# A change to a kernel

A Trainium2 kernel in raw Bass. Each change is traced through the code before it is run; then its result is given, and at the end why.

## The inputs

From the reference program:

~~~python
D_MODEL = 1024
BATCH = 1
SEQ = 2048
DEPTH = 2
DEC_BATCH = 1
DEC_SEQ = 64
PAST_LEN = 2048
CHUNK = 64
HEAD_DIM = 64
QBLK = 128
BRANCH_W = D_MODEL // 2
H_A = BRANCH_W // HEAD_DIM
A_BACK_CHUNKS = 8
A_WINDOW = A_BACK_CHUNKS * CHUNK
A_REL_CLIP = 128
H_B = BRANCH_W // HEAD_DIM
FORGET_BIAS_INIT = 4.0
H_C = BRANCH_W // HEAD_DIM
KV_C = max(1, H_C // 4)
C_WINDOW = 128
C_BACK_CHUNKS = C_WINDOW // CHUNK
H_D = BRANCH_W // HEAD_DIM
H_IDX = 4
D_IDX = 64
TOPK_MAX = 256
NUM_BUCKETS = 32
T5_MAX_DISTANCE = 128
NORM_EPS = 1e-6
NEG_INF = -1e30
N_AB = DEPTH - DEPTH // 2
N_CD = DEPTH // 2
D_A = H_A * HEAD_DIM
D_B = H_B * HEAD_DIM
D_C = H_C * HEAD_DIM
D_D = H_D * HEAD_DIM
D_MIX = D_A + D_B
AB_SIZES = (D_A, D_A, D_A, D_A, D_B, D_B, D_B, D_B, H_B)
CD_SIZES = (D_C, KV_C * HEAD_DIM, KV_C * HEAD_DIM, D_C, D_D, HEAD_DIM, HEAD_DIM, H_IDX * D_IDX, D_IDX, H_IDX, D_D)
P_AB = sum(AB_SIZES)
P_CD = sum(CD_SIZES)
kernel_name = 'hybrid_chunk_stream_encoder_step'
~~~

The reference program's inputs, by name, type and shape:

~~~text
x_prompt: float32 [1, 2048, 1024]
x_sample: float32 [1, 64, 1024]
cache_a_k: float32 [1, 1, 512, 8, 64]
cache_a_v: float32 [1, 1, 512, 8, 64]
cache_b_k: float32 [1, 1, 2048, 8, 64]
cache_b_v: float32 [1, 1, 2048, 8, 64]
cache_b_logf: float32 [1, 1, 2048, 8]
cache_c_k: float32 [1, 1, 128, 2, 64]
cache_c_v: float32 [1, 1, 128, 2, 64]
cache_d_k: float32 [1, 1, 2048, 64]
cache_d_v: float32 [1, 1, 2048, 64]
cache_d_idx: float32 [1, 1, 2048, 64]
norm_g: float32 [2, 1024]
w_in_ab: float32 [1, 1024, 4104]
b_forget: float32 [1, 8]
a_rel_table: float32 [1, 257, 8]
w_out_ab: float32 [1, 1024, 1024]
w_in_cd: float32 [1, 1024, 2756]
sinks_c: float32 [1, 8]
w_out_cd: float32 [1, 1024, 1024]
t5_table: float32 [32, 16]
final_g: float32 [1024]
~~~

## The kernel

This version passes the check below. Parts that the changes do not touch are left out, as marked.

~~~python
import numpy as np
import concourse.bass as bass
from concourse import mybir
from contextlib import ExitStack
F32 = mybir.dt.float32
BF16 = mybir.dt.bfloat16
F32R = mybir.dt.float32r
I32 = mybir.dt.int32
ALU = mybir.AluOpType
ACT = mybir.ActivationFunctionType
AX = mybir.AxisListType
P = 128
D = 1024
KT = D // P
SEQ = 2048
NB = SEQ // P + 1
LAST = NB - 1
ROWS = NB * P
HD = 64
PAIR = 2 * HD
HALF = D // 2
BANK = 512
CHUNK_TILES = BANK // P
TOPK = 256
NIDX = 4
RC = -(-ROWS // BANK)
TUNITS = HALF // P * RC
VW_W = 2 * HD + HD + NIDX
KC_U, KD_U, QI_U = 0, RC, 2 * RC
QG2_UNITS = 2 * TUNITS + 2 * NB
# ... lines 31 to 35 left out
SEL_BLOCKS = [*range(FIRST_SEL + 1, NB - N_SIGN + 1), FIRST_SEL, *range(NB - N_SIGN + 1, NB)]
NSEL = len(SEL_BLOCKS)
# ... lines 38 to 51 left out
def allocate(nc, stack, prefix):
# ... lines 53 to 57 left out
    def sb(name, shape, dt=F32):
        return stack.enter_context(nc.sbuf_tensor(f"{prefix}_{name}", shape, dt))
    def ps(name, shape=(P, BANK), dt=F32):
        return stack.enter_context(nc.psum_tensor(f"{prefix}_{name}", list(shape), dt))
    def sem(name):
        sems.append(nc.alloc_semaphore(f"{prefix}_{name}"))
        return sems[-1]
    return sb, ps, sem
class BiasTiles:
    def __init__(self, nc, d, sb, ps, sem):
        self.nc, self.d = nc, d
        H = self.H = 8
        LA, LT = 768, 384
# ... lines 71 to 79 stand in the diff
        self.mask = sb("mask", [P, 5 * P])
        self.bank = [ps(f"bank{k}") for k in range(4)]
        self.loaded, self.lines, self.rel, self.stored, self.flipped, self.kept, self.out = (sem(n) for n in (
            "b_loaded", "b_lines", "b_relative", "b_stored", "b_flipped", "b_kept", "b_out"))
        self.backs = [sem(f"b_back_in{k}") for k in range(3)]
        self.pieces = [(k, h, c, min(w, c + BANK)) for k, w in enumerate(widths) for h in range(H)
                       for c in range(0, w, BANK)]
        self.ends = [max(n for n, x in enumerate(self.pieces) if x[0] == k) + 1 for k in range(3)]
    def load(self, sp):
        d = self.d
        sp.dma_start(self.rev[:], d.a_rev).then_inc(self.loaded, 16)
        sp.dma_start(self.t5[:], d.t5_t).then_inc(self.loaded, 16)
        sp.dma_start(self.mask[:], d.mask_a).then_inc(self.loaded, 16)
        sp.dma_start(self.flip[:], d.flip).then_inc(self.loaded, 16)
# ... lines 94 to 103 stand in the diff
                sp.dma_start(self.tile[k][:, h, :],
                             bass.AP(line.tensor, (first + h) * length, [[1, P], [1, self.widths[k]]])
                             ).then_inc(self.backs[k], 16)
        for k, dst in enumerate((d.bias_a, d.bias_c, d.bias_d)):
            sp.wait_ge(self.kept, self.ends[k])
            sp.dma_start(dst.rearrange("h p n -> p h n"), self.tile[k][:]).then_inc(self.out, 16)
        sp.wait_ge(self.out, 48)
    def reverse(self, pe, n):
        k, h, c0, c1 = self.pieces[n]
        if n == 0:
            pe.wait_ge(self.loaded, 64)
        if n == 0 or self.pieces[n - 1][0] != k:
            pe.wait_ge(self.backs[k], 16 * self.H)
        if n >= 4:
            pe.wait_ge(self.kept, n - 3)
        self.nc.tensor.matmul(self.bank[n % 4][:, 0:c1 - c0], self.flip[:], self.tile[k][:, h, c0:c1],
                              start=True, stop=True).then_inc(self.flipped, 1)
    def draw(self, dve):
        nc, H, line_t, t5 = self.nc, self.H, self.line_t, self.t5
        dve.wait_ge(self.loaded, 64)
        nc.vector.tensor_copy(self.line_a[:, 0:512], self.rev[:, 0:1].broadcast_to([H, 512])).then_inc(self.lines, 1)
        nc.vector.tensor_copy(self.line_a[:, 512:768], self.rev[:, 1:257]).then_inc(self.lines, 1)
        for lo, hi, bucket in self.d.t5_runs:
# ... lines 127 to 133 stand in the diff
        dst, src = self.tile[k][:, h, c0:c1], self.bank[n % 4][:, 0:c1 - c0]
        by_tile = lambda ap: ap.rearrange("p (t c) -> p t c", c=P)
        if k == 0:
            self.nc.vector.tensor_tensor(dst, src, self.mask[:, c0:c1], ALU.add).then_inc(self.kept, 1)
        elif k == 1:
            self.nc.vector.tensor_tensor(by_tile(dst), by_tile(src), by_tile(self.mask[:])[:, 0:5:4, :], ALU.add
                                         ).then_inc(self.kept, 1)
        else:
            self.nc.vector.tensor_copy(dst, src).then_inc(self.kept, 1)
# ... lines 143 to 151 stand in the diff
        var = sb("var", [P, NB])
        expo = sb("expo", [P, 1])
        rstd = sb("rstd", [P, NB])
        g = sb("g", [P, KT])
        ident = sb("ident", [P, P])
        pT = [ps(f"pT{k}") for k in range(4)]
        consts, squared, varied, rooted, scaled, fixed, turned, kept, rounded, split = (sem(n) for n in (
            "consts", "squared", "varied", "rooted", "scaled", "fixed", "turned", "kept", "rounded", "split"))
        xin = [sem(f"xin{k}") for k in range(NX)]
        G = KT // CHUNK_TILES
        FIRST, EACH = 8, 4
        pieces_behind = lambda b: range(min((b - FIRST) * EACH, len(tiles.pieces)) if b >= FIRST else 0,
                                        min((b - FIRST + 1) * EACH, len(tiles.pieces)) if b >= FIRST else 0)
        assert pieces_behind(NB - 1).stop == len(tiles.pieces)
        with nc.Block() as block:
            @block.sync
            def _(sp):
                tiles.load(sp)
                sp.dma_start(g[:], d.g1).then_inc(consts, 16)
                sp.dma_start(ident[:], d.ident).then_inc(consts, 16)
                tiles.move(sp)
            @block.scalar
            def _(act):
                def load(b):
                    if b >= NX:
                        act.wait_ge(turned, (b - NX + 1) * G)
                    act.dma_start(x[b % NX][:], d.x[b * P:(b + 1) * P, :]).then_inc(xin[b % NX], 16)
                for b in range(NX):
                    load(b)
                def square(b):
                    act.wait_ge(xin[b % NX], 16 * (b // NX + 1))
                    if b >= 1:
# ... lines 184 to 207 stand in the diff
                for b in range(NB):
                    pe.wait_ge(scaled, b + 1)
                    for q in range(G):
                        u = b * G + q
                        if u >= 4:
                            pe.wait_ge(kept, u - 3)
                        for k in range(CHUNK_TILES):
                            f = (q * CHUNK_TILES + k) * P
                            last = nc.tensor.transpose(pT[u % 4][:, k * P:(k + 1) * P], x[b % NX][:, f:f + P], ident[:])
                        last.then_inc(turned, 1)
                    for n in pieces_behind(b):
                        tiles.reverse(pe, n)
            @block.vector
            def _(dve):
                def variance(b):
# ... lines 223 to 233 stand in the diff
                for b in range(NB):
                    if b + 1 < NB:
                        variance(b + 1)
                    if b >= 2:
                        dve.wait_ge(split, b - 1)
                    for q in range(G):
                        u = b * G + q
                        dve.wait_ge(turned, u + 1)
                        ks = slice(q * CHUNK_TILES, (q + 1) * CHUNK_TILES)
                        nc.vector.tensor_tensor(h[b % 2][:, ks, :],
# ... lines 244 to 254 stand in the diff
    return [(0, b) for b in range(NB)]
def project(nc, sems, hT, W, pA, stage, passes, groups, w_view, dests):
    w_in, w_free, mm, ev, stored, passed_sp = sems
    units = [(j, n, c, r) for j, (kind, _) in enumerate(groups) for n, (c, r) in enumerate(group_units(kind))]
    NU = len(units)
    ring = Ring(NU, len(pA))
    turns = len(groups) // 2
    def load(sp):
        with sp.Fori(0, passes) as i:
            for j, (kind, w) in enumerate(groups):
                sp.wait_ge(w_free[j % 2], i * turns + j // 2 + 1)
                sp.sem_inc(passed_sp, 1)
                sp.dma_start(W[j % 2][:, :, 0:w], w_view(i, j)).then_inc(w_in[j % 2], 16)
    def multiply(pe):
        for k in range(2):
            pe.sem_inc(w_free[k], 1)
        with pe.Fori(0, passes) as i:
            for u, (j, n, c, r) in enumerate(units):
# ... lines 273 to 276 left out
                pe.wait_ge(ev[s], ring.before(i, u) + 1)
                for k in range(KT):
                    if kind == "T":
                        w = min(BANK, ROWS - r * BANK)
                        last = nc.tensor.matmul(pA[s][:, 0:w], W[j % 2][:, k, c * P:(c + 1) * P],
                                                hT[:, k, r * BANK:r * BANK + w], start=(k == 0), stop=(k == KT - 1))
                    else:
                        last = nc.tensor.matmul(pA[s][:, 0:w], hT[:, k, r * P:(r + 1) * P],
# ... lines 285 to 289 left out
    def evacuate(eng, mine, scalar):
        for s in mine:
            eng.sem_inc(ev[s], 1)
        if scalar:
            for s in range(2):
                eng.sem_inc(stored[s], 16)
        with eng.Fori(0, passes) as i:
            for u, (j, n, c, r) in enumerate(units):
                w = BANK if groups[j][0] == "T" else groups[j][1]
                s = ring.slot(u)
                if s in mine:
                    eng.wait_ge(mm, i * NU + u + 1)
                    eng.wait_ge(stored[s], ring.before(i, u) * 16 + 16)
                    if scalar:
                        nc.scalar.activation(stage[s][:, 0:w], pA[s][:, 0:w], ACT.Copy).then_inc(ev[s], 1)
                    else:
                        nc.vector.tensor_copy(stage[s][:, 0:w], pA[s][:, 0:w]).then_inc(ev[s], 1)
                if scalar:
                    eng.wait_ge(ev[s], ring.through(i, u) + 1)
                    eng.dma_start(dests[j](i, n), stage[s][:, 0:w]).then_inc(stored[s], 16)
        if scalar:
            for s in range(2):
                eng.wait_ge(stored[s], passes * ring.per_pass[s] * 16 + 16)
    return load, multiply, evacuate
def project_semaphores(sem, banks=2):
    return ([sem(f"w_in{j}") for j in range(2)], [sem(f"w_free{j}") for j in range(2)],
            sem("products"), [sem(f"staged{s}") for s in range(banks)], [sem(f"stored{s}") for s in range(2)],
            sem("passed_sp"))
def project_ab(nc, d, h_hi, h_lo):
    GW = BANK // 2
    PASSES, GROUPS = 2, 4 * HALF // GW
    with ExitStack() as st:
        sb, ps, sem = allocate(nc, st, "ab")
# ... lines 323 to 325 left out
        stage = [sb(f"stage{s}", [P, BANK]) for s in range(2)]
# ... lines 327 to 333 left out
        pA = [ps(f"pA{s}") for s in range(2)]
# ... lines 335 to 337 left out
        raw_in, rounded, split, mm, passed_sp, passed_dve = (sem(n) for n in (
# ... lines 339 to 341 left out
        ev = [sem(f"staged{s}") for s in range(2)]
        stored = [sem(f"stored{s}") for s in range(2)]
        chunks = [(c, min(BANK, ROWS - c)) for c in range(0, ROWS, BANK)]
        units = []
        for j in range(GROUPS):
            mine = [(c, r) for c in range(GW // P) for r in range(RC)] if j < GROUPS // 2 else [(0, b) for b in range(NB)]
# ... lines 348 to 352 left out
        def dest(i, j, n):
            kind, half = j // 2, j % 2
            if kind < 2:
                return (d.q1, d.k1)[kind][bass.ds(i, 1), half * (GW // P * RC) + n].rearrange("g p c -> (g p) c")
# ... lines 357 to 365 left out
        def round_group(act, i, j):
            act.wait_ge(raw_in, i * (GROUPS * 16) + j * 16 + 16)
            act.wait_ge(w_free[j % 2], i * turns + j // 2 + 1)
            nc.scalar.activation(W_hi[j % 2][:], raw[:], ACT.Copy).then_inc(rounded, 1)
        def split_group(dve, i, j):
            dve.wait_ge(raw_in, i * (GROUPS * 16) + j * 16 + 16)
            dve.wait_ge(rounded, i * GROUPS + j + 1)
            nc.vector.tensor_tensor(W_lo[j % 2][:], raw[:], W_hi[j % 2][:].bitcast(F32), ALU.subtract).then_inc(split, 1)
        def evacuate(eng, mine, scalar, prepare):
            for s in mine:
                eng.sem_inc(ev[s], 1)
            if scalar:
                for s in range(2):
                    eng.sem_inc(stored[s], 16)
            prepare(eng, 0, 0)
            with eng.Fori(0, PASSES) as i:
                for u, (j, n, c, r) in enumerate(units):
                    w = BANK if j < GROUPS // 2 else GW
                    s = ring.slot(u)
                    if s in mine:
                        eng.wait_ge(mm, i * NU + u + 1)
                        eng.wait_ge(stored[s], ring.before(i, u) * 16 + 16)
                        if scalar:
                            nc.scalar.activation(stage[s][:, 0:w], pA[s][:, 0:w], ACT.Copy).then_inc(ev[s], 1)
                        else:
                            nc.vector.tensor_copy(stage[s][:, 0:w], pA[s][:, 0:w]).then_inc(ev[s], 1)
                    if scalar:
                        eng.wait_ge(ev[s], ring.through(i, u) + 1)
                        eng.dma_start(dest(i, j, n), stage[s][:, 0:w]).then_inc(stored[s], 16)
                    if n == PREFETCH:
                        prepare(eng, i + (j + 1) // GROUPS, (j + 1) % GROUPS)
            if scalar:
                for s in range(2):
                    eng.wait_ge(stored[s], PASSES * ring.per_pass[s] * 16 + 16)
        with nc.Block() as block:
            @block.sync
            def _(sp):
# ... lines 403 to 405 left out
                def load(at, i, j):
                    if not isinstance(at, int) or at > 0:
                        sp.wait_ge(split, at)
                        sp.sem_inc(passed_sp, 1)
                    src = d.w_ab[bass.ds(i * GROUPS + j, 1)].rearrange("g (k p) c -> p (g k) c", p=P)
                    sp.dma_start(raw[:], src).then_inc(raw_in, 16)
                load(0, 0, 0)
                load(1, 0, 1)
# ... lines 414 to 418 left out
                for j in range(2, GROUPS):
                    load(j, 0, j)
                with sp.Fori(1, PASSES) as i:
                    for j in range(GROUPS):
                        load(i * GROUPS + j, i, j)
                load(PASSES * GROUPS, 0, 0)
                sp.wait_ge(fst, 48)
            @block.gpsimd
            def _(pool):
                pool.wait_ge(fst, 48)
                pool.wait_ge(fsum, 2)
                for x, line in enumerate((az, seq_s)):
# ... lines 431 to 434 left out
                    nc.gpsimd.tensor_tensor(line[:], line[:], z[:], ALU.subtract).then_inc(nf_split, 1)
# ... lines 436 to 440 left out
            def _(pe):
# ... lines 442 to 444 left out
                for n, (c, w) in enumerate(chunks):
                    if n >= 2:
                        pe.wait_ge(fz, n - 1)
                    products(pF[n % 2][0:8, 0:w], lambda k: (wf_hi[:, k, :], wf_lo[:, k, :]),
                             lambda k: (h_hi[:, k, c:c + w], h_lo[:, k, c:c + w])).then_inc(fmm, 1)
                with pe.Fori(0, PASSES) as i:
                    for u, (j, n, c, r) in enumerate(units):
                        s = ring.slot(u)
                        if n == 0:
                            pe.wait_ge(split, i * GROUPS + j + 1)
                        pe.wait_ge(ev[s], ring.before(i, u) + 1)
                        if j < GROUPS // 2:
                            w = min(BANK, ROWS - r * BANK)
                            cols, rows = slice(c * P, (c + 1) * P), slice(r * BANK, r * BANK + w)
                            last = products(pA[s][:, 0:w], lambda k: (W_hi[j % 2][:, k, cols], W_lo[j % 2][:, k, cols]),
                                            lambda k: (h_hi[:, k, rows], h_lo[:, k, rows]))
                        else:
                            rows = slice(r * P, (r + 1) * P)
                            last = products(pA[s][:, 0:GW], lambda k: (h_hi[:, k, rows], h_lo[:, k, rows]),
# ... lines 464 to 469 left out
            def _(act):
                act.wait_ge(small, 48)
                nc.scalar.activation(wf_hi[:], wf[:], ACT.Copy).then_inc(wf_split, 1)
                round_group(act, 0, 0)
                act.wait_ge(chain, 1)
                nc.scalar.activation(az[:], az[:], ACT.Exp, scale=-1.0).then_inc(exped, 1)
# ... lines 476 to 479 left out
            def _(dve):
# ... lines 481 to 483 left out
                nc.vector.tensor_tensor(wf_lo[:], wf[:], wf_hi[:].bitcast(F32), ALU.subtract).then_inc(wf_split, 1)
# ... lines 485 to 489 left out
                nc.vector.scalar_tensor_tensor(az[:], z[:], -1.0, z[:], ALU.mult, ALU.max).then_inc(chain, 1)
                dve.wait_ge(lned, 1)
                nc.vector.scalar_tensor_tensor(z[:], z[:], 0.0, az[:], ALU.min, ALU.subtract).then_inc(gated, 1)
                dve.wait_ge(gated, 1)
                nc.vector.tensor_copy(seq_s[:, SEQ:ROWS], z[:, SEQ:ROWS]).then_inc(chain, 1)
                nc.vector.tensor_tensor_scan(az[:], zero[:].broadcast_to([8, ROWS]), z[:], 0.0,
                                             ALU.add, ALU.subtract).then_inc(fsum, 1)
                dve.wait_ge(chain, 2)
                nc.vector.tensor_tensor_scan(seq_s[:], zero[:].broadcast_to([8, ROWS]), seq_s[:], 0.0,
                                             ALU.add, ALU.subtract).then_inc(fsum, 1)
# ... lines 500 to 592 left out
def attention_by_keys(nc, d, caches, q_src, k_src, v_src, ck_src, cv_src, out_dst):
# ... lines 594 to 600 left out
    with ExitStack() as st:
        sb, ps, sem = allocate(nc, st, "attAB")
# ... lines 603 to 689 left out
        def round_item(act, h, n):
# ... lines 691 to 694 left out
            hi, w, scale = ((k_a, ROWS, 1.0), (q_a, ROWS, HD ** -0.5), (c_a, n_cache[h] * P, 1.0))[n]
            nc.scalar.activation(hi[j][:, 0:w], raw[m % 2][:, 0:w], ACT.Copy, scale=scale).then_inc(rounded, 1)
        def split_queries(dve, h):
            j, m = h % 2, ITEMS * h + 1
            dve.wait_ge(rounded, m + 1)
            nc.vector.tensor_scalar(q_b[j][0:FORGET, :], q_a[j][0:FORGET, :].bitcast(F32), only_q[0:FORGET, 0:1], None,
                                    ALU.mult).then_inc(copied, 1)
            dve.wait_ge(copied, h + 1)
            nc.vector.scalar_tensor_tensor(q_a[j][HD:P, :], raw[m % 2][HD:P, 0:ROWS], HD ** -0.5,
                                           q_a[j][HD:P, :].bitcast(F32), ALU.mult, ALU.subtract).then_inc(q_split, 1)
        def split_keys(pool, h, n):
            j, m = h % 2, ITEMS * h + n
            pool.wait_ge(rounded, m + 1)
# ... lines 708 to 721 left out
        with nc.Block() as block:
# ... lines 723 to 758 left out
            def _(pe):
# ... lines 760 to 765 left out
                def maximum(m):
# ... lines 767 to 780 left out
                    rows = slice(b * P, (b + 1) * P)
# ... lines 782 to 887 left out
            def _(act):
# ... lines 889 to 895 left out
                def keep_row(u):
# ... lines 897 to 900 left out
                    nc.scalar.activation(q_b[h % 2][SHIFT:FORGET, blocks[0] * P:blocks[0] * P + w],
                                         p_s[g % 3][SHIFT:FORGET, 0:w], ACT.Copy).then_inc(row_kept, 1)
                def keep(u):
# ... lines 904 to 907 left out
                    nc.scalar.activation(o_t[u % 2][:, 0:w], p_o[u % 2][0:VW, 0:w], ACT.Copy).then_inc(o_kept, 1)
# ... lines 909 to 922 left out
            def _(dve):
# ... lines 924 to 941 left out
                def negate(u):
# ... lines 943 to 953 left out
                    nc.vector.tensor_tensor(lo, nm[u % 2][:, 0:n, :], hi.bitcast(F32), ALU.subtract).then_inc(shifted, 1)
# ... lines 955 to 999 left out
                for tile, w in ((k_b, ROWS), (c_b, WIDEST * P)):
                    for j in pair:
                        nc.vector.tensor_scalar(tile[j][HD:AUX, :], tile[j][HD:AUX, :].bitcast(F32), shown[HD:AUX, 0:1], None,
                                                ALU.mult).then_inc(fixed, 1)
# ... lines 1004 to 1074 left out
        turns = lambda b: range(-(-self.tiles[b] // CHUNK_TILES)) if kind == "D" else range(0)
# ... lines 1076 to 1118 left out
def attention_by_blocks(nc, d, kind, q_first, key_srcs, out_dst):
# ... lines 1120 to 1127 left out
    with ExitStack() as st:
        sb, ps, sem = allocate(nc, st, "att" + kind)
# ... lines 1130 to 1232 left out
        with nc.Block() as block:
            @block.sync
            def _(sp):
                sp.dma_start(ident[:], d.ident).then_inc(consts, 16)
                sp.dma_start(bias[:], (d.bias_c if kind == "C" else d.bias_d).rearrange("h p n -> p h n")).then_inc(consts, 16)
                if kind == "C":
                    sp.dma_start(sink[:], d.sinks.broadcast_to([P, HEADS])).then_inc(consts, 16)
# ... lines 1240 to 1450 left out
            def _(act):
                def round_keys(m):
# ... lines 1453 to 1455 left out
                    nc.scalar.activation(hi[g][:], raw[m % 2][:, 0:w], ACT.Copy).then_inc(key_rounded, 1)
                def round_queries(b):
# ... lines 1458 to 1460 left out
                    nc.scalar.activation(q_a[b % NQ][:], q_raw[b % NRAW][:], ACT.Copy, scale=HD ** -0.5).then_inc(q_rounded, 1)
                def keep_mask(b, k):
# ... lines 1463 to 1468 left out
                    nc.scalar.activation(msk_t[b % 2][:, k * BANK:k * BANK + w], p_s[g % 3][:, 0:w], ACT.Copy).then_inc(mask_kept, 1)
                def keep_row(u):
# ... lines 1471 to 1473 left out
                    nc.scalar.activation(q_b[b % NQ][SHIFT:AUX, x * GROUP:(x + 1) * GROUP, :],
                                         p_s[g % 3][SHIFT:AUX, :].rearrange("p (h n) -> p h n", n=P), ACT.Copy).then_inc(row_kept, 1)
# ... lines 1476 to 1489 left out
                def keep(u):
# ... lines 1491 to 1493 left out
                    nc.scalar.activation(o_t[u % 2][:], p_o[u % 2][0:VW, :], ACT.Copy).then_inc(o_kept, 1)
# ... lines 1495 to 1521 left out
            def _(dve):
# ... lines 1523 to 1528 left out
                def split_queries(b):
                    s = b % NQ
                    dve.wait_ge(q_copied, b + 1)
                    nc.vector.scalar_tensor_tensor(q_a[s][HD:P], q_raw[b % NRAW][HD:P], HD ** -0.5, q_a[s][HD:P].bitcast(F32),
                                                   ALU.mult, ALU.subtract).then_inc(q_split, 1)
# ... lines 1534 to 1562 left out
                def negate(u):
# ... lines 1564 to 1575 left out
                    nc.vector.tensor_tensor(lo, nm[u % 2][:], hi.bitcast(F32), ALU.subtract).then_inc(shifted, 1)
# ... lines 1577 to 1594 left out
                def output(u):
# ... lines 1596 to 1608 left out
                    nc.vector.tensor_tensor(o[b % 2][:, x * GROUP * HD:(x + 1) * GROUP * HD].rearrange("p (h c) -> p h c", c=HD),
                                            view[:, :, 0:HD], rs[u % 2][:].broadcast_to([P, GROUP, HD]), ALU.mult).then_inc(o_out, 1)
# ... lines 1611 to 1653 left out
def mix_out(nc, d, tag, o_dram, gate_of, w_dram, x_dram, g_dram, hT, rows_dram):
    final = hT is None
    with ExitStack() as st:
        sb, ps, sem = allocate(nc, st, tag)
# ... lines 1658 to 1660 left out
        expo = sb("expo", [P, 1])
# ... lines 1662 to 1669 left out
        sq = [sb(f"sq{k}", [P, D]) for k in pair]
# ... lines 1671 to 1673 left out
        var = [sb(f"var{k}", [P, 1]) for k in pair]
        rstd = [sb(f"rstd{k}", [P, 1]) for k in pair]
        G = KT // CHUNK_TILES
# ... lines 1677 to 1682 left out
        (rows_in, x_in, sig, gated, mixed, m_turned, m_rounded, m_kept, multiplied, added, squared, varied, rooted, normed,
         h_turned, h_kept, stored) = ([sem(f"{n}{k}") for k in pair] for n in (
# ... lines 1685 to 1711 left out
        with nc.Block() as block:
            @block.sync
            def _(sp):
# ... lines 1715 to 1721 left out
                def load(n, s):
                    if isinstance(n, int) and n == 0 and s == 1:
                        weights()
                    rows = bass.ds((n * 2 + s) * P, P)
                    sp.wait_ge(m_turned[s], n * G)
                    sp.sem_inc(passed_sp, 1)
                    sp.dma_start(o[s][:], o_dram[rows, :]).then_inc(rows_in[s], 16)
                    sp.dma_start(gt[s][:, 0:HALF], gate_of[0][rows, :]).then_inc(rows_in[s], 16)
                    sp.dma_start(gt[s][:, HALF:D], gate_of[1][rows, :]).then_inc(rows_in[s], 16)
                def load_x(n, s):
                    rows = bass.ds((n * 2 + s) * P, P)
                    sp.wait_ge(normed[s], n)
                    sp.sem_inc(passed_sp, 1)
                    sp.wait_ge(stored[s], n * 16)
                    sp.sem_inc(passed_sp, 1)
                    sp.dma_start(x[s][:], x_dram[rows, :]).then_inc(x_in[s], 16)
                in_turn(sp, load, load_x)
            @block.scalar
            def _(act):
# ... lines 1741 to 1744 left out
                def lead(n, s):
                    if is_first(n, s):
                        sigmoid(0, 0)
                        for k in range(KT):
                            act.wait_ge(w_in[k % NRAW], 16 * (k // NRAW + 1))
                            nc.scalar.activation(W_hi[:, k, :], raw[k % NRAW][:], ACT.Copy).then_inc(w_rounded, 1)
                    act.wait_ge(multiplied[s], n)
                    for q in range(G):
                        act.wait_ge(m_turned[s], n * G + q + 1)
# ... lines 1754 to 1758 left out
                def trail(n, s):
                    act.wait_ge(added[s], n * G + G)
                    act.wait_ge(varied[s], n)
                    nc.scalar.activation(sq[s][:], x[s][:], ACT.Square, accum_out=ss[s][:]).then_inc(squared[s], 1)
                    if final:
                        act.wait_ge(stored[s], n * 16)
                    else:
                        act.dma_start(rows_dram[bass.ds((n * 2 + s) * P, P), :], x[s][:]).then_inc(stored[s], 16)
                        act.wait_ge(h_turned[s], n * G)
                    act.wait_ge(rooted[s], n + 1)
                    nc.scalar.activation(xn[s][:], x[s][:], ACT.Copy, scale=rstd[s][:]).then_inc(normed[s], 1)
                    if final:
                        act.wait_ge(h_kept[s], n + 1)
                        act.dma_start(rows_dram[bass.ds((n * 2 + s) * P, P), :], xn[s][:]).then_inc(stored[s], 16)
                in_turn(act, lead, trail)
                act.wait_ge(stored[0], (LAST // 2 + 1) * 16)
                act.wait_ge(stored[1], (LAST // 2) * 16)
            @block.gpsimd
            def _(pool):
                nc.gpsimd.memset(expo[:], -0.5).then_inc(fixed, 1)
                pool.wait_ge(fixed, 1)
                def gate(n, s):
                    pool.wait_ge(sig[s], n + 1)
                    pool.wait_ge(rows_in[s], n * 48 + 48)
                    nc.gpsimd.tensor_tensor(gt[s][:], gt[s][:], sg[s][:], ALU.mult).then_inc(gated[s], 1)
                    pool.wait_ge(gated[s], n + 1)
                    nc.gpsimd.tensor_tensor(o[s][:], o[s][:], gt[s][:], ALU.mult).then_inc(mixed[s], 1)
# ... lines 1786 to 1790 left out
                def trail(n, s):
                    pool.wait_ge(varied[s], n + 1)
                    pool.wait_ge(normed[s], n)
                    nc.gpsimd.tensor_tensor(rstd[s][:], var[s][:], expo[:], ALU.pow).then_inc(rooted[s], 1)
                in_turn(pool, lead, trail)
            @block.tensor
            def _(pe):
# ... lines 1798 to 1807 left out
                def multiply(n, s):
                    if is_first(n, s):
                        pe.wait_ge(w_split, KT)
                    pe.wait_ge(m_kept[s], n * G + G)
                    pe.wait_ge(added[s], n * G)
# ... lines 1813 to 1836 left out
            def _(dve):
# ... lines 1838 to 1842 left out
                def lead(n, s):
                    for q in range(G):
                        dve.wait_ge(m_rounded[s], n * G + q + 1)
                        ks = slice(q * CHUNK_TILES, (q + 1) * CHUNK_TILES)
                        nc.vector.tensor_tensor(m_lo[s][:, ks, :], pM[q][:].rearrange("p (k n) -> p k n", k=CHUNK_TILES),
                                                m_hi[s][:, ks, :].bitcast(F32), ALU.subtract).then_inc(m_kept[s], 1)
                def keep_normed(n, s):
                    for q in range(G):
                        dve.wait_ge(h_turned[s], n * G + q + 1)
                        ks = slice(q * CHUNK_TILES, (q + 1) * CHUNK_TILES)
                        nc.vector.tensor_tensor(hT[:, ks, bass.ds((n * 2 + s) * P, P)],
                                                pH[q][:].rearrange("p (k n) -> p k n", k=CHUNK_TILES),
                                                g[:, ks].unsqueeze(2).broadcast_to([P, CHUNK_TILES, P]),
                                                ALU.mult).then_inc(h_kept[s], 1)
                def trail(n, s):
# ... lines 1858 to 1862 left out
                    dve.wait_ge(squared[s], n + 1)
                    dve.wait_ge(rooted[s], n)
                    nc.vector.tensor_scalar(var[s][:], ss[s][:], 1.0 / D, EPS, ALU.mult, ALU.add).then_inc(varied[s], 1)
                    if final:
                        dve.wait_ge(normed[s], n + 1)
                        nc.vector.tensor_tensor(xn[s][:], xn[s][:], g[:], ALU.mult).then_inc(h_kept[s], 1)
# ... lines 1869 to 1873 left out
def project_index(nc, d, hT):
    with ExitStack() as st:
        sb, ps, sem = allocate(nc, st, "ix")
        W = [sb("W0", [P, KT, BANK]), sb("W1", [P, KT, VW_W])]
        stage = [sb(f"stage{s}", [P, BANK]) for s in range(2)]
        pA = [ps(f"pA{s}") for s in range(2)]
        sems = project_semaphores(sem)
        with nc.Block() as block:
            load, multiply, evacuate = project(
                nc, sems, hT, W, pA, stage, 1, [("T", BANK), ("N", VW_W)],
# ... lines 1884 to 1893 left out
def index_scores(nc, d, sc):
    with ExitStack() as st:
        sb, ps, sem = allocate(nc, st, "is")
# ... lines 1897 to 1922 left out
        with nc.Block() as block:
            @block.sync
            def _(sp):
# ... lines 1926 to 1932 left out
                def queries(n):
# ... lines 1934 to 1937 left out
                    for half in halves:
                        for h in range(NIDX):
                            u = QI_U + h // 2 * RC + b // CHUNK_TILES
# ... lines 1941 to 1949 left out
            def _(pe):
                pe.wait_ge(cleared, 2)
                for u, (n, h, a, w, _) in enumerate(units):
# ... lines 1953 to 1959 left out
                    ks = slice(a * P, (a + w) * P)
# ... lines 1961 to 1968 left out
            def _(act):
                def queries(n):
# ... lines 1971 to 1973 left out
                    nc.scalar.activation(q2[n % 2][:], q_raw[n % 2][:], ACT.Copy).then_inc(q_rounded, 1)
                def round_keys(m):
                    act.wait_ge(k_in, (m + 1) * 32)
                    hi, lo, w = keys[m]
                    nc.scalar.activation(hi[:], k_raw[:, 0:w], ACT.Copy).then_inc(k_rounded, 1)
# ... lines 1979 to 1991 left out
            def _(dve):
                def queries(n):
                    dve.wait_ge(q_in[n % 2], (n // 2 + 1) * 16 * 2 * NIDX)
                    dve.wait_ge(q_rounded, n + 1)
                    lo = slice(HD, PAIR)
                    nc.vector.tensor_tensor(q2[n % 2][lo], q_raw[n % 2][lo], q2[n % 2][lo].bitcast(F32), ALU.subtract
                                            ).then_inc(q_split, 1)
                def split_keys(m):
# ... lines 2000 to 2002 left out
                    nc.vector.tensor_tensor(lo[0:HD], k_raw[0:HD, 0:w], hi[0:HD].bitcast(F32), ALU.subtract
# ... lines 2004 to 2007 left out
                for u, (n, h, a, w, end) in enumerate(units):
# ... lines 2009 to 2017 left out
                    if h == 0:
                        nc.vector.tensor_scalar(dst, rl[u % 3][:, 0:w * P], weight, None, ALU.mult).then_inc(summed, 1)
                    else:
                        dve.wait_ge(summed, place[(n, h - 1, a)] + 1)
                        nc.vector.scalar_tensor_tensor(dst, rl[u % 3][:, 0:w * P], weight, dst, ALU.mult, ALU.add
# ... lines 2023 to 2027 left out
def top_k(nc, d, sc, sem, sb):
# ... lines 2029 to 2033 left out
    kept = sb("kept", [P, NSEL])
# ... lines 2035 to 2048 left out
    STEPS, TOPBIT = 32, -2 ** 31
# ... lines 2050 to 2053 left out
    def search(dve):
# ... lines 2055 to 2062 left out
        for s in range(STEPS):
            bit = STEPS - 1 - s
# ... lines 2065 to 2089 left out
    def remember(dve, s):
        if s == 0:
            nc.vector.tensor_copy(kept[:], cnt[0][:]).then_inc(remembered, 1)
        else:
            dve.wait_ge(remembered, s)
            nc.vector.copy_predicated(kept[:], pred[s % 2][:], cnt[s % 2][:]).then_inc(remembered, 1)
# ... lines 2096 to 2106 left out
    def masks(dve):
        tail = slice(NOWN, NSEL)
        done = STEPS * NOWN
        dve.wait_ge(turned, STEPS)
        remember(dve, STEPS - 1)
# ... lines 2112 to 2120 left out
        for k in range(N_SIGN):
# ... lines 2122 to 2124 left out
            nc.vector.tensor_scalar(junk[0][:, 0:w], sc[n][:], T[:, n:n + 1], -LOWEST, ALU.is_le, ALU.mult
                                    ).then_inc(fixed, 1)
            dve.wait_ge(fixed, 3 + 2 * k)
            nc.vector.tensor_tensor_reduce(out=rank[:, 0:w], in0=junk[0][:, 0:w], in1=sc[n][:], scale=1.0,
# ... lines 2129 to 2132 left out
        dve.wait_ge(remembered, STEPS)
        nc.vector.copy_predicated(T[:, tail], pred[0][:, tail], above[:]).then_inc(fixed, 1)
        nc.vector.tensor_tensor(kept[:, tail], kept[:, tail], limit[:, tail], ALU.subtract).then_inc(fixed, 1)
        dve.wait_ge(fixed, at + 2)
        nc.vector.scalar_tensor_tensor(kept[:, tail], kept[:, tail], 2.0 * TOPK - 0.5, cnt[0][:, tail],
                                       ALU.add, ALU.subtract).then_inc(fixed, 1)
        dve.wait_ge(fixed, at + 3)
        nc.vector.copy_predicated(kept[:, tail], pred[0][:, tail], cnt[0][:, tail]).then_inc(fixed, 1)
        dve.wait_ge(fixed, at + 4)
        nc.vector.tensor_scalar(left[:], kept[:], -1.0, TOPK + 0.5, ALU.mult, ALU.add).then_inc(fixed, 1)
# ... lines 2143 to 2149 left out
        for n, w in enumerate(widths):
# ... lines 2151 to 2153 left out
            nc.vector.tensor_tensor_scan(rank[:, 0:w], junk[n % 2][:, 0:w], zero[:].broadcast_to([P, w]), 0.0,
# ... lines 2155 to 2163 left out
            nc.vector.tensor_tensor(gate[:, 0:w], junk[n % 2][:, 0:w], gate[:, 0:w], ALU.mult).then_inc(chosen, 1)
# ... lines 2165 to 2167 left out
    def open_gate(act, n):
# ... lines 2169 to 2171 left out
            act.wait_ge(chosen, 2 * n)
        else:
            act.wait_ge(signed, STEPS * N_SIGN)
        nc.scalar.activation(gate[:, 0:w], rank[:, 0:w], ACT.Sign, bias=room[:, n:n + 1], scale=-1.0).then_inc(gated, 1)
    def leave(act, n):
        act.wait_ge(chosen, 2 * n + 2)
        nc.scalar.activation(out[n], more[:, 0:widths[n]], ACT.Copy, scale=-NEG, bias=NEG).then_inc(outed, 1)
    def send(sp, n):
        sp.wait_ge(outed, n + 1)
        sp.dma_start(d.select[SEL_BLOCKS[n], :, 0:widths[n]], out[n]).then_inc(sent, 16)
    return search, signs, masks, open_gate, leave, send, sent
def project_cd(nc, d, hT, sc):
    with ExitStack() as st:
# ... lines 2185 to 2191 stand in the diff
        w_view = lambda j: d.w_cd[j].rearrange("(k p) c -> p k c", p=P)
        search, signs, masks, open_gate, leave, send, sent = top_k(nc, d, sc, sem, sb)
# ... lines 2194 to 2200 stand in the diff
        while int(LEAD + u * PACE) < STEPS:
            in_step[int(LEAD + u * PACE)].append(u)
            u += 1
        for k in range(EARLY):
            in_mask[0].append(u)
            u += 1
        tiles = 0
        for n, b in enumerate(SEL_BLOCKS):
            tiles += b + 1
            while u < QG2_UNITS and tiles >= TILES:
                in_mask[n + 1].append(u)
                u += 1
                tiles -= TILES
        in_mask[NSEL] += range(u, QG2_UNITS)
        with nc.Block() as block:
            _, multiply, _ = project(nc, sems, hT, W, pA, stage, 1, groups, None, None)
            @block.sync
            def _(sp):
                def load(j):
                    sp.wait_ge(w_free[j % 2], j // 2 + 1)
                    sp.dma_start(W[j % 2][:], w_view(j)).then_inc(w_in[j % 2], 16)
                def store(u):
                    sp.wait_ge(ev[u % BANKS], u // BANKS + 2)
                    sp.dma_start(rows[u * P:(u + 1) * P, :], stage[u % 2][:]).then_inc(stored[u % 2], 16)
                    if u in last_of:
                        load(last_of[u] + 2)
                load(0)
                load(1)
                for s in range(STEPS):
# ... lines 2230 to 2234 left out
                    send(sp, n)
                    for u in in_mask[n + 1]:
                        store(u)
                for s in range(2):
                    sp.wait_ge(stored[s], QG2_UNITS // 2 * 16)
                sp.wait_ge(sent, 16 * NSEL)
            block.tensor(multiply)
            @block.scalar
            def _(act):
                for bank in range(BANKS):
                    act.sem_inc(ev[bank], 1)
                def evacuate(u):
# ... lines 2247 to 2253 stand in the diff
                        for u in at.get(k, []):
                            evacuate(u)
                        signs(act, s, k)
                for u in in_mask[0]:
                    evacuate(u)
                for n in range(NSEL):
                    open_gate(act, n)
                    leave(act, n)
                    for u in in_mask[n + 1]:
                        evacuate(u)
            @block.vector
            def _(dve):
                search(dve)
                masks(dve)
def t5_runs():
    half, exact, far = 16, 8, 128
    rel = np.arange(384) - 255
    n = np.abs(rel)
    large = exact + (np.log(np.maximum(n, 1).astype(np.float32) / np.float32(exact))
                     / np.float32(np.log(far / exact)) * np.float32(half - exact)).astype(np.int32)
    bucket = np.where(rel > 0, half, 0) + np.where(n < exact, n, np.minimum(large, half - 1))
    cuts = [0] + [m for m in range(1, 384) if bucket[m] != bucket[m - 1]] + [384]
    return [(a, b, int(bucket[a])) for a, b in zip(cuts[:-1], cuts[1:])]
def encoder_step(nc, d):
    d.t5_runs = t5_runs()
    def units_of(units, first, rows):
        return units[bass.ds(first, RC), rows].rearrange("r p c -> p r c")
    def half(j):
        return slice(j * HD, (j + 1) * HD)
    def tiles_of(ap):
        return ap.rearrange("(t p) c -> p t c", p=P)
    with ExitStack() as st:
        h_hi, h_lo = (st.enter_context(nc.sbuf_tensor(n, [P, KT, ROWS], F32R)) for n in ("h_hi", "h_lo"))
        first_norm(nc, d, h_hi, h_lo)
        project_ab(nc, d, h_hi, h_lo)
    cached = ((d.cache_a_k, d.cache_a_v), (d.cache_b_k, d.cache_b_v))
    cols = lambda h: slice(h % HEADS * HD, (h % HEADS + 1) * HD)
    attention_by_keys(nc, d, {"A": d.cache_a_k.shape[1] // P, "B": SEQ // P},
                      lambda h: units_of(d.q1[h // HEADS], h % HEADS // 2 * RC, half(h % 2)),
                      lambda h: units_of(d.k1[h // HEADS], h % HEADS // 2 * RC, half(h % 2)),
# ... lines 2294 to 2297 left out
    with ExitStack() as st:
        hT = st.enter_context(nc.sbuf_tensor("hT_cd", [P, KT, ROWS], F32))
        mix_out(nc, d, "mix1", d.o, (d.gate1[0], d.gate1[1]), d.w_out_ab, d.x, d.g2, hT, d.x1)
        sc = [st.enter_context(nc.sbuf_tensor(f"score{b}", [P, (b + 1) * P], F32)) for b in SEL_BLOCKS]
# ... lines 2302 to 2304 left out
    def keys_c(g):
        mine, v = slice(g * HD, (g + 1) * HD), d.vw[:, g * HD:(g + 1) * HD]
        return (d.kq[KC_U:KC_U + RC, mine].rearrange("r p c -> p r c"), d.cache_c_k[mine, :],
                tiles_of(v[0:SEQ, :]), v[SEQ:ROWS, :], tiles_of(d.cache_c_v[:, mine]))
    def keys_d(g):
        v = d.vw[:, 2 * HD:3 * HD]
        return (d.kq[KD_U:KD_U + RC, 0:HD].rearrange("r p c -> p r c"), d.cache_d_k,
                tiles_of(v[0:SEQ, :]), v[SEQ:ROWS, :], tiles_of(d.cache_d_v))
    attention_by_blocks(nc, d, "C", 0, keys_c, lambda b: d.o2[b * P:(b + 1) * P, 0:HALF])
    attention_by_blocks(nc, d, "D", TUNITS, keys_d, lambda b: d.o2[b * P:(b + 1) * P, HALF:D])
    gates2 = [d.qg2[2 * TUNITS + g * NB:2 * TUNITS + (g + 1) * NB].rearrange("b p c -> (b p) c") for g in range(2)]
    mix_out(nc, d, "mix2", d.o2, gates2, d.w_out_cd, d.x1, d.g3.broadcast_to([P, D]), None, d.y)
def kernel(**inputs):
# ... lines 2318 to 2334 left out
    pad = _np.zeros((ROWS - SEQ - 64, D), _np.float32)
# ... lines 2336 to 2345 left out
    give("w_ab", w[:, cols].reshape(D, 16, HALF // 2).transpose(1, 0, 2))
# ... lines 2347 to 2358 left out
    give("g3", a["final_g"].reshape(1, D))
# ... lines 2360 to 2375 left out
    scratch("line_a", (8, 768))
    scratch("line_t", (16, 384))
    scratch("line_d", (16, 384))
# ... lines 2379 to 2381 left out
    scratch("q1", (2, TUNITS, P, BANK))
# ... lines 2383 to 2386 left out
    scratch("o", (ROWS, D))
    scratch("o2", (ROWS, D))
    scratch("x1", (ROWS, D))
    scratch("select", (NB, P, ROWS), BF16)
    outs = ("y", "logf", "k1", "v1", "kq", "vw")
    scratch("y", (ROWS, D), kind="ExternalOutput")
    scratch("logf", (8, ROWS), kind="ExternalOutput")
    scratch("k1", (2, TUNITS, P, BANK), kind="ExternalOutput")
    scratch("v1", (2, ROWS, HALF), kind="ExternalOutput")
    scratch("kq", (TUNITS, P, BANK), kind="ExternalOutput")
# ... lines 2397 to 2400 left out
    p, s = slice(0, SEQ), slice(SEQ, SEQ + 64)
    def lay(block, rows, heads):
        part = block[rows]
        shape = (1, 1, part.shape[0]) + ((heads, HD) if heads else (HD,))
        return _np.ascontiguousarray(part).reshape(shape)
    def rows_first(units):
        return units.reshape(HALF // P, RC, P, BANK).transpose(1, 3, 0, 2).reshape(RC * BANK, HALF)
# ... lines 2408 to 2413 left out
    wa, wc = slice(SEQ - 512, SEQ), slice(SEQ - 128, SEQ)
# ... lines 2415 to 2419 left out
~~~

## The check

Each version is built for the chip and then run in the instruction-level simulator with its race detector on. The run must end, and the outputs must be finite and agree with the reference within bounds. A version can fail by a data race, a semaphore race, a deadlock, NaN or inf, wrong values, a read of memory that it has not written, or a refusal by the build. The simulator fills memory that was never written with NaN and refuses most reads of bytes that still belong to an earlier tile. The race detector takes semaphore waits and drains, with what follows from them, as order. Queue order serves between TensorE's matmuls and transposes, except in the row-tile case below; on another engine it does not order a compute instruction's write after an earlier compute instruction's read, whatever the distance. It also counts as data races, when nothing orders them, two engines on one PSUM bank and 32-partition quadrant, reads included; two matmuls from different row tiles of one tiling mode into one bank and quadrant; and two Pool instructions in which different Q7 cores both read or both write the same 16 partitions, the cores being counted from each operand's start partition. A wait on an engine's compute instruction covers its earlier compute instructions. Most reads of SBUF or PSUM bytes last written under another tensor's name are refused, padding included.

## Change 1, to the kernel above

~~~diff
--- before.py
+++ after.py
@@ -71,9 +71,9 @@
         self.lengths = (LA, LT)
         self.rev = sb("rev", [H, 257])
         self.t5 = sb("t5", [2 * H, 32])
-        self.line_a = sb("line_a", [H, LA])
+        lines = sb("lines", [32 + 2 * H, LA])
+        self.line_a, self.line_d = lines[0:H, :], lines[32:32 + 2 * H, 0:LT]
         self.line_t = sb("line_t", [2 * H, LT])
-        self.line_d = sb("line_d", [2 * H, LT])
         self.flip = sb("flip", [P, P])
         self.widths = widths = [5 * P, 2 * P, 2 * P]
         self.tile = [sb(f"tile{k}", [P, H, w]) for k, w in enumerate(widths)]
@@ -94,10 +94,10 @@
     def move(self, sp):
         d, (LA, LT) = self.d, self.lengths
         sp.wait_ge(self.lines, 2 + len(d.t5_runs))
-        sp.dma_start(d.line_a, self.line_a[:]).then_inc(self.stored, 16)
+        sp.dma_start(d.line_a, self.line_a).then_inc(self.stored, 16)
         sp.dma_start(d.line_t, self.line_t[:]).then_inc(self.stored, 16)
         sp.wait_ge(self.rel, 1)
-        sp.dma_start(d.line_d, self.line_d[:]).then_inc(self.stored, 16)
+        sp.dma_start(d.line_d, self.line_d).then_inc(self.stored, 16)
         sp.wait_ge(self.stored, 48)
         for k, (line, first, length) in enumerate(((d.line_a, 0, LA), (d.line_t, 0, LT), (d.line_d, self.H, LT))):
             for h in range(self.H):
@@ -127,7 +127,7 @@
             nc.vector.tensor_copy(line_t[:, lo:hi], t5[:, bucket:bucket + 1].broadcast_to([2 * H, hi - lo])
                                   ).then_inc(self.lines, 1)
         dve.wait_ge(self.lines, 2 + len(self.d.t5_runs))
-        nc.vector.tensor_scalar(self.line_d[:], line_t[:], t5[:, 15:16], None, ALU.subtract).then_inc(self.rel, 1)
+        nc.vector.tensor_scalar(self.line_d, line_t[:], t5[:, 15:16], None, ALU.subtract).then_inc(self.rel, 1)
     def keep(self, dve, n):
         k, h, c0, c1 = self.pieces[n]
         dve.wait_ge(self.flipped, n + 1)
@@ -143,9 +143,9 @@
 def first_norm(nc, d, h_hi, h_lo):
     with ExitStack() as st:
         sb, ps, sem = allocate(nc, st, "norm1")
-        NX = 3
+        NX = 4
         x = [sb(f"x{k}", [P, D]) for k in range(NX)]
-        sq = sb("sq", [P, D])
+        sq = sb("sq", [P, D], BF16)
         tiles = BiasTiles(nc, d, sb, ps, sem)
         h = [sb(f"h{k}", [P, KT, P]) for k in range(2)]
         ss = sb("ss", [P, NB])
@@ -184,24 +184,41 @@
                         act.wait_ge(squared, b)
                     nc.scalar.activation(sq[:], x[b % NX][:], ACT.Square,
                                          accum_out=ss[:, b:b + 1]).then_inc(squared, 1)
+                def round_rows(b):
+                    act.wait_ge(kept, (b + 1) * G)
+                    nc.scalar.activation(h_hi[:, :, b * P:(b + 1) * P], h[b % 2][:], ACT.Copy).then_inc(rounded, 1)
                 square(0)
                 for b in range(NB):
                     if b + 1 < NB:
                         square(b + 1)
-                    act.wait_ge(kept, (b + 1) * G)
-                    nc.scalar.activation(h_hi[:, :, b * P:(b + 1) * P], h[b % 2][:], ACT.Copy).then_inc(rounded, 1)
-                    if b + NX < NB:
-                        load(b + NX)
+                    act.wait_ge(rooted, b + 1)
+                    act.wait_ge(squared, b + 1)
+                    nc.scalar.activation(x[b % NX][:], x[b % NX][:], ACT.Copy, scale=rstd[:, b:b + 1]).then_inc(scaled, 1)
+                    if b >= 1:
+                        round_rows(b - 1)
+                        if b - 1 + NX < NB:
+                            load(b - 1 + NX)
+                round_rows(NB - 1)
             @block.gpsimd
             def _(pool):
+                def root(b):
+                    pool.wait_ge(varied, b + 1)
+                    nc.gpsimd.tensor_tensor(rstd[:, b:b + 1], var[:, b:b + 1], expo[:], ALU.pow).then_inc(rooted, 1)
+                def leave(b):
+                    pool.wait_ge(rounded, b + 1)
+                    rows = slice(b * P, (b + 1) * P)
+                    nc.gpsimd.tensor_tensor(h_lo[:, :, rows], h[b % 2][:], h_hi[:, :, rows].bitcast(F32), ALU.subtract
+                                            ).then_inc(split, 1)
                 nc.gpsimd.memset(expo[:], -0.5).then_inc(fixed, 1)
                 pool.wait_ge(fixed, 1)
                 for b in range(NB):
-                    pool.wait_ge(varied, b + 1)
-                    nc.gpsimd.tensor_tensor(rstd[:, b:b + 1], var[:, b:b + 1], expo[:], ALU.pow).then_inc(rooted, 1)
-                    pool.wait_ge(rooted, b + 1)
-                    nc.gpsimd.tensor_tensor(x[b % NX][:], x[b % NX][:], rstd[:, b:b + 1].broadcast_to([P, D]), ALU.mult
-                                            ).then_inc(scaled, 1)
+                    if b >= 2:
+                        pool.wait_ge(split, b - 1)
+                    root(b)
+                    if b >= 1:
+                        pool.wait_ge(rooted, b + 1)
+                        leave(b - 1)
+                leave(NB - 1)
             @block.tensor
             def _(pe):
                 pe.wait_ge(consts, 32)
@@ -223,11 +240,6 @@
                     dve.wait_ge(squared, b + 1)
                     nc.vector.tensor_scalar(var[:, b:b + 1], ss[:, b:b + 1], 1.0 / D, EPS, ALU.mult, ALU.add
                                             ).then_inc(varied, 1)
-                def leave(b):
-                    dve.wait_ge(rounded, b + 1)
-                    rows = slice(b * P, (b + 1) * P)
-                    nc.vector.tensor_tensor(h_lo[:, :, rows], h[b % 2][:], h_hi[:, :, rows].bitcast(F32), ALU.subtract
-                                            ).then_inc(split, 1)
                 tiles.draw(dve)
                 variance(0)
                 dve.wait_ge(consts, 32)
@@ -244,11 +256,8 @@
                                                 pT[u % 4][:].rearrange("p (k n) -> p k n", k=CHUNK_TILES),
                                                 g[:, ks].unsqueeze(2).broadcast_to([P, CHUNK_TILES, P]),
                                                 ALU.mult).then_inc(kept, 1)
-                    if b >= 1:
-                        leave(b - 1)
                     for n in pieces_behind(b):
                         tiles.keep(dve, n)
-                leave(NB - 1)
 def group_units(kind):
     if kind == "T":
         return [(c, r) for c in range(HALF // P) for r in range(RC)]
@@ -2185,7 +2194,7 @@
         sb, ps, sem = allocate(nc, st, "cd")
         W = [sb(f"W{j}", [P, KT, BANK]) for j in range(2)]
         stage = [sb(f"stage{s}", [P, BANK]) for s in range(2)]
-        BANKS = 4
+        BANKS = 8
         pA = [ps(f"pA{s}") for s in range(BANKS)]
         sems = project_semaphores(sem, BANKS)
         w_in, w_free, mm, ev, stored, passed_sp = sems
@@ -2194,7 +2203,7 @@
         groups = [("T", BANK), ("T", BANK), ("N", BANK), ("N", BANK)]
         last_of = {TUNITS - 1: 0, 2 * TUNITS - 1: 1}
         rows = d.qg2.rearrange("u p c -> (u p) c")
-        STEPS, LEAD, PACE, EARLY, TILES = 32, 2, 0.6, 4, 6
+        STEPS, LEAD, PACE, EARLY, TILES = 32, 4, 0.56, 4, 6
         in_step = [[] for _ in range(STEPS)]
         in_mask = [[] for _ in range(NSEL + 1)]
         u = 0
@@ -2247,7 +2256,8 @@
                     act.wait_ge(mm, u + 1)
                     if u >= 2:
                         act.wait_ge(stored[u % 2], u // 2 * 16)
-                    nc.scalar.activation(stage[u % 2][:], pA[u % BANKS][:], ACT.Copy).then_inc(ev[u % BANKS], 1)
+                    w = ROWS - (RC - 1) * BANK if u < 2 * TUNITS and u % RC == RC - 1 else BANK
+                    nc.scalar.activation(stage[u % 2][:, 0:w], pA[u % BANKS][:, 0:w], ACT.Copy).then_inc(ev[u % BANKS], 1)
                 for s in range(STEPS):
                     at = {3: in_step[s][0:1], N_SIGN - 1: in_step[s][1:]}
                     for k in range(N_SIGN):
~~~

### Trace

1. Hunks in order.
 - BiasTiles: `line_a` and `line_d` become views of one `lines` [48, 768] tensor, at partitions 0:8 and 32:48 (columns 0:384).
 - move and draw: the `[:]` is dropped from those views.
 - first_norm: `NX` 3→4, and `sq` becomes BF16.
 - Scalar: takes over the scaling of x; round_rows and load lag one block.
 - Pool: roots, and now does the h_lo subtraction.
 - Vector: loses leave.
 - project_cd: `BANKS` 4→8, `LEAD, PACE` 4, 0.56, and the evacuation is narrowed on ragged units.

2. Does first_norm still fit in SBUF? Bytes per partition:
 - h_hi and h_lo: 8·2176·4·2 = 139264. x: 16384, giving 155648. sq: 2048, giving 157696.
 - rev 1028, t5 128, lines 3072, line_t 1536, flip 512: 163972.
 - tile (640+256+256)·8·4 = 36864: 200836. mask 2560: 203396. h 8192: 211588.
 - ss, var and rstd 204, expo 4, g 32, ident 512: 212340.

 The Trainium skill's SBUF page gives 224−16, about 208 KiB. That leaves about 500 bytes. Rounding each tensor up to 32 bytes adds 140, to 212480; rounding to 64 gives 212672. Both fit. Any fixed builder constants are not printed, so a small risk stays on this sum.

3. Are the line views legal and written before they are read? draw writes `self.line_a[:, 0:512]` and `[:, 512:768]` at partitions 0:8. The subtraction writes `self.line_d` at partitions 32:48 from `line_t` and `t5`, both starting at 0. The two inputs share a quadrant, and the output starts on a quadrant boundary. The DMA of line_a may overlap the write of line_d, but their partitions are disjoint. The DMA of line_d follows `sp.wait_ge(self.rel, 1)`. Gap rows 8:32 and columns 384:768 of the lower part are never read.

4. Does BF16 `sq` harm the sum? `accum_out=ss[:, b:b + 1]` is F32, and the skill's activation-table page says the accumulator adds the fp32 results. `sq` itself is read nowhere. Successive writes of it are held by `act.wait_ge(squared, b)`.

5. The x ring with four slots. Loads 0..3 go out first. At ACT iteration b=1, `load(b - 1 + NX)` is load(4), which waits turned ≥ (4−4+1)·2 = 2: block 0 transposed. At b=13 it is load(16), waiting turned ≥ 26, which is block 12, and 16%4 = 12%4 = 0. At b=14, 17<17 fails. square(16) waits xin[0] ≥ 16·5 = 80, and loads 0, 4, 8, 12, 16 supply exactly 80. The overwrite by DMA is ordered after the scaling and squaring, because PE waited `scaled` before the transposes.

6. In-place scaling on ACT: `activation(x, x, ACT.Copy, scale=rstd[:, b:b + 1])`. Is the earlier read by square(b) ordered before this write? `act.wait_ge(squared, b + 1)` stands in front. rstd comes from Pool and `act.wait_ge(rooted, b + 1)` covers it, root(b) being the (b+1)-th increment. The same operand form (Copy, pointer scale) appears in mix_out. Pool no longer touches x.

7. Possible cycle, first trip. ACT does square(0), square(1), then waits rooted 1. DVE does draw, then variance(0) on squared 1, so varied 1; Pool root(0) follows, then ACT scales 0. At Pool b=1, root(1) needs varied 2, which is variance(1) at DVE iteration 0, already enabled by square(1). ACT b=1: square(2), rooted 2, scale 1, round_rows(0) waits kept 2. DVE keeps block 0 once PE has turned it, with scaled 1 present. Pool leave(0) waits rounded 1.

8. Middle trip, b=8. ACT: square(9) (load(9) was issued at b=6), rooted 9, scale 8, round_rows(7) on kept 16. DVE iteration 7 needs squared 9, which was given at ACT iteration 7, then split ≥ 6. That is leave(5), on rounded 6, from ACT iteration 6. Pool b=8 waits split ≥ 7, which is leave(6), already issued in its iteration 7, then root(8) on varied 9, from DVE iteration 7. load(11) waits turned ≥ 16, whose transposes need only scaled 8 and kept 12..13. The bias pieces starting at block 8 run after the transposes on PE and after kept on DVE; their loads come from the sync queue, which up to those loads waits for nothing in the norm pipeline. Every wait points backwards.

9. Last trip, b=16. There is no square(17). ACT scales 16, does round_rows(15), then round_rows(16) on kept 34. Pool does leave(15) on rounded 16, then leave(16) on rounded 17. The counts close: rounded 17, split 17.

10. h reuse after the Vector leave is removed. DVE at block b writes h[b%2] after `dve.wait_ge(split, b - 1)`. That means leave(b−2) has finished, and it had itself waited for rounded b−1. So both readers, ACT and Pool, precede the write. h_lo is written only by Pool in separate rows; Pool reads h_hi after `rounded`.

11. Pool operands. h, h_hi and h_lo are all SBUF, starting at partition 0, so each Q7 core stays on its own 16 partitions. leave reads nothing that the preceding root wrote. expo is guarded by `fixed`. Writing an F32R tensor from Pool is new in this block, and the printed lines do not show the dtypes of Pool's other splits, so this rests on ordinary dtype handling. The page on Bass shows no ban. The block's exit barrier is not printed; the old code ended on an unwaited DVE leave, and this one ends on Pool.

12. project_cd PSUM: eight F32 banks of 2 KiB fill 16 KiB exactly. top_k receives only `sem, sb`, and the earlier phases close their stacks. SBUF does not grow.

13. First use of banks 4..7. RC=5 and ROWS=2176, so at unit 4 PE writes only 2176−2048 = 128 columns of bank 4, whose columns 128:512 have never been written. The evacuation has w=128, since 4<40 and 4%5=4, so it reads only those. Unit 9 uses bank 1, unit 39 bank 7, and both narrow. Group 1 starts at 20, a multiple of 5. Units ≥40 are "N", full width.

14. But the store still sends `stage[u % 2][:]`, all 512 columns. Are they written? At u=4, stage[0] holds unit 2's full row; at u=9, stage[1] holds unit 7's. The bytes are finite, under the same name, and ordered by `stored` (32 at u=4, 64 at u=9) before the rewrite. The qg2 tail belongs to rows beyond 2176, block 16 using columns 0:128 only, and qg2 is not an output.

15. Ring and schedule. ev[bank] starts at 1; unit 8 needs ev[0] ≥ 2, given by unit 0. store(8) waits ev[0] ≥ 3, which unit 8 supplies. Ring's body is unseen, but one pass over 74 units with u%8 is consistent. int(4+0.56u)<32 holds for u=0..49; u=50 gives 32. So 50 units as before (2+0.6·50=32), and the mask part is unchanged. Units land in order in steps 4..31.

16. Weighing: no fault was traced. The riskiest new access is the ragged read of fresh bank 4, closed by `w = ROWS - (RC - 1) * BANK ...`; next is the in-place scaling, closed by `act.wait_ge(squared, b + 1)`. What remains is the margin of about 500 bytes and the F32R write from Pool, either of which would be a build refusal. The forecast is a pass.

Verdict before the run: it passes the check (chance of passing: 85 in 100).

### Result

The version passed the check.

## Why change 1 passed

A near version read memory that it had not written, or went out of bounds:

~~~text
RuntimeError: Attempt to read data for psum tensor cd_pA4 (id: 39) accessed memory that's potentially conflicting with
  - mix1_pY2 (line 61, 
~~~

From that version to this one:

~~~diff
--- before.py
+++ after.py
@@ -2257,5 +2257,6 @@
                     if u >= 2:
                         act.wait_ge(stored[u % 2], u // 2 * 16)
-                    nc.scalar.activation(stage[u % 2][:], pA[u % BANKS][:], ACT.Copy).then_inc(ev[u % BANKS], 1)
+                    w = ROWS - (RC - 1) * BANK if u < 2 * TUNITS and u % RC == RC - 1 else BANK
+                    nc.scalar.activation(stage[u % 2][:, 0:w], pA[u % BANKS][:, 0:w], ACT.Copy).then_inc(ev[u % BANKS], 1)
                 for s in range(STEPS):
                     at = {3: in_step[s][0:1], N_SIGN - 1: in_step[s][1:]}
~~~

The easiest place to break is the first use of a new PSUM bank. `BANKS = 8` sends unit 4 to `pA4`. With RC = 5 and ROWS = 2176, unit 4 is the ragged one: `w = min(BANK, ROWS - r * BANK)` gives 2176 − 2048 = 128, so the matmuls write columns 0:128 of 512.

The near version copied `pA[u % BANKS][:]`, all 512 columns. Its message names `cd_pA4` and `mix1_pY2`: columns 128:512 still belonged to the earlier tensor. The check's rule on bytes last written under another tensor's name decides it. The only differing lines set `w` to 128 when `u < 2 * TUNITS and u % RC == RC - 1`, and slice both operands.

With four banks, units 0 to 3 filled every bank to 512 columns. Unit 4 then fell on bank 0 and read unit 0's old tail under the same name. With eight, units 0 to 3 and 5 to 7 fill their banks, and only bank 4 starts ragged.

The store still sends all of `stage[u % 2][:]`. Its tail at unit 4 is unit 2's, written under the same name; the store's wait on `ev` for unit 4 also covers that earlier ACT write.

On a chip. No chip run of this version is shown, and a pass in the simulator leaves that open.

The trace in hindsight. The forecast was right. Step 13 decided it, finding the ragged unit on fresh bank 4 and the line that narrows the read. Two details are false. Step 13 says columns 128:512 "have never been written"; the near message shows them held by `mix1_pY2`. Step 8 says the transposes for load(11) need "kept 12..13"; they are units 14 and 15, and `pe.wait_ge(kept, u - 3)` gives 11 and 12.

The pass settles the build doubts of steps 2 and 11: the margin of about 500 bytes and the Pool write into F32R. Step 11 leaned on a guess about dtypes. Step 14's use of the qg2 tail and step 15's `Ring` rested on left-out lines.

To carry over. When a change adds PSUM banks to a rotation, find which unit first lands on each new bank and compare the columns its matmuls write with the columns its evacuation reads, since fewer banks may have hidden a ragged unit behind an earlier full one.
